# A change to a kernel

A Trainium2 kernel in raw Bass. Each change is traced through the code before it is run; then its result is given, and at the end why.

## The inputs

From the reference program:

~~~python
D_MODEL = 1024
BATCH = 1
SEQ = 1024
DEPTH = 1
DEC_BATCH = 8
DEC_SEQ = 8
PAST_LEN = 256
PAGE_SIZE = 128
HEAD_DIM = 64
N_HEADS = D_MODEL // HEAD_DIM
H_A = (3 * N_HEADS) // 8
G_B = N_HEADS // 4
H_C = N_HEADS - H_A - G_B
W_A = H_A * HEAD_DIM
W_B = G_B * HEAD_DIM
W_C = H_C * HEAD_DIM
MIX_WIDTH = W_A + W_B + W_C
GDN_CONV = 4
GDN_CHUNK = 64
CHUNK = 128
FOX_QBLOCK = 128
D_FF = 2816
FFN_CONV = 3
N_IN = 4 * W_A + 2 * H_A + 2 * W_B + 3 * W_C + H_C
EPS = 1e-6
NEG_INF = -1e30
kernel_name = 'hymba_gdn_gmlp_fox_convffn_step'
~~~

The reference program's inputs, by name, type and shape:

~~~text
x_prompt: float32 [1, 1024, 1024]
x_sample: float32 [8, 8, 1024]
state_gdn_conv: float32 [1, 8, 3, 1152]
state_gdn_S: float32 [1, 8, 6, 64, 64]
cache_fox_k: float32 [1, 20, 128, 6, 64]
cache_fox_v: float32 [1, 20, 128, 6, 64]
cache_fox_logf: float32 [1, 20, 128, 6]
state_ffn_conv: float32 [1, 8, 2, 5632]
page_table: int32 [8, 2]
c_prompt: float32 [1, 1024]
c_sample: float32 [8, 1024]
w_ada: float32 [1, 1024, 6144]
b_ada: float32 [1, 6144]
g_pre_mix: float32 [1, 1024]
g_post_mix: float32 [1, 1024]
g_pre_ffn: float32 [1, 1024]
g_post_ffn: float32 [1, 1024]
w_in: float32 [1, 1024, 3218]
w_out: float32 [1, 1024, 1024]
gdn_conv_w: float32 [1, 4, 1152]
gdn_A_log: float32 [1, 6]
gdn_dt_bias: float32 [1, 6]
gdn_norm_g: float32 [1, 64]
chunk_ln_g: float32 [1, 256]
chunk_ln_b: float32 [1, 256]
chunk_w_s: float32 [1, 4, 128, 128]
chunk_b_s: float32 [1, 4, 128]
fox_f_bias: float32 [1, 6]
w_up: float32 [1, 1024, 5632]
ffn_conv_w: float32 [1, 3, 5632]
w_down: float32 [1, 2816, 1024]
~~~

## The kernel

This version passes the check below. Parts that the changes do not touch are left out, as marked.

~~~python
from contextlib import ExitStack
import concourse.bass as bass
import numpy as np
from concourse import mybir
F32 = mybir.dt.float32
BF16 = mybir.dt.bfloat16
F32R = mybir.dt.float32r
I32 = mybir.dt.int32
ACT = mybir.ActivationFunctionType
ALU = mybir.AluOpType
AX = mybir.AxisListType
P = 128
D = 1024
KD = D // P
SEQ = 1024
NT = SEQ // P
NBATCH = 8
SSEQ = 8
NSAMP = NBATCH * SSEQ
TOK = SEQ + NSAMP
HD = 64
H_A, G_B, H_C = 6, 4, 6
# ... lines 23 to 39 left out
COLS = tuple((c, min(THIRD, TOK - c)) for c in range(0, TOK, THIRD))
REST = SEQ - 2 * THIRD
TM_PARTS = ((W_A, 2 * W_B), (0, W_A), (W_A + 2 * W_B, W_C))
# ... lines 43 to 49 left out
C_CAUS = C_ROW48 + H_C * SSEQ
C_BLK = C_CAUS + SSEQ
C_HALF = C_BLK + NBATCH
C_COMB = C_HALF + 2
C_SEL9 = C_COMB + 5 * H_A
C_END = C_SEL9 + NSEQ
D_SEL = 0
D_LVL = D_SEL + 2 * H_A * P
# ... lines 58 to 64 stand in the diff
    i, j = np.arange(P)[:, None], np.arange(P)[None, :]
    c[:, C_ID:C_ID + P] = i == j
    c[:, C_TRI:C_TRI + P] = j >= i
    c[:, C_TRI8:C_TRI8 + NSAMP] = ((j >= i) & (j // SSEQ == i // SSEQ))[:, :NSAMP]
    for q in range(4):
        for h in range(H_A):
            o = C_PAIR + (h // 2) * P + (h % 2) * HD
            c[32 * q + h, o:o + HD] = 1
# ... lines 73 to 88 left out
R_BETA, R_LNQ, R_LNK, R_LNB, R_GC, R_ND, R_REST = 0, H_A, 2 * H_A, 3 * H_A, 32, 64, 96
COMBINED = (((R_BETA, 1.0),),
            ((R_GC, -1.0), (R_LNK, -0.5)),
            ((R_GC, 1.0), (R_LNB, 1.0), (R_LNK, -0.5)),
            ((R_GC, 1.0), (R_LNQ, -0.5)),
            ((R_REST, 1.0), (R_LNK, -0.5)))
def delta_constants():
    c = np.zeros((P, D_END), np.float32)
# ... lines 97 to 105 stand in the diff
    c[:, D_BD:D_BD + P] = i // 16 == j // 16
    c[:, D_MASK:D_MASK + P] = np.where(j >= i, 0.0, NEG)
    c[:, D_MASK + P:D_MASK + 2 * P] = np.where(j > i, 0.0, NEG)
    i, j = i[:NSAMP], j[:, :NSAMP]
    same = i // SSEQ == j // SSEQ
    c[:NSAMP, D_MASK8:D_MASK8 + NSAMP] = np.where((j >= i) & same, 0.0, NEG)
    c[:NSAMP, D_MASK8 + NSAMP:D_MASK8 + 2 * NSAMP] = np.where((j > i) & same, 0.0, NEG)
    return c
def reset_rows():
    r = np.ones((2 * H_A, TOK), np.float32)
# ... lines 116 to 120 left out
    def __init__(self, eng, sem, base=0):
        self.eng, self.sem, self.base, self.n = eng, sem, base, 0
    def link(self, ins, K=None):
# ... lines 124 to 132 left out
    for sem, n in waits:
        eng.wait_ge(sem, n)
def after(eng, sem, n):
    if not (isinstance(n, int) and n <= 0):
        eng.wait_ge(sem, n)
# ... lines 138 to 143 left out
    def sem(name, ahead=0):
        taken.append(nc.alloc_semaphore(name=name))
        if ahead:
            nc.sync.sem_inc(taken[-1], ahead)
        return taken[-1]
    return sem
def flat(ap):
    return ap.rearrange("p a n -> p (a n)")
# ... lines 152 to 171 left out
def token_projection(nc, ctx, K):
    with ExitStack() as own:
        sem = stage_semaphores(nc, own)
        sb = lambda n, s, d=F32: own.enter_context(nc.sbuf_tensor(n, s, d))
# ... lines 176 to 222 left out
        ln_chain, ln_var, ln_v, ln_r, vln_set, mix_mm, ob_chain, ob_set, gate_set, half_set, ws_set, cv_out = (
            sem("tp_" + n) for n in "ln_chain ln_var ln_v ln_r vln_set mix_mm ob_chain ob_set gate_set half_set ws_set cv_out".split())
# ... lines 225 to 230 left out
        def _(sp):
# ... lines 232 to 239 left out
            def raw_load(r):
                s, i = r // 4, r % 4
                c0, n = TM_PARTS[s]
# ... lines 243 to 245 left out
                sp.dma_start(raw[:, r % 2, :, 0:n], K.w_tm_d[:, 2 * i:2 * i + 2, c0:c0 + n]).then_inc(raw_in[r % 2], 16)
# ... lines 247 to 305 left out
        def _(pool):
# ... lines 307 to 324 left out
            def lo(t):
                pool.wait_ge(hi_set, t + 1)
                pool.tensor_tensor(K.h_lo[:, :, cols(t)], hs[:, :, 0:ROWS[t]], K.h_hi[:, :, cols(t)], ALU.subtract).then_inc(lo_set, 1)
# ... lines 328 to 333 left out
            def split(r):
                s, i = r // 4, r % 4
                n = TM_PARTS[s][1]
                pool.wait_ge(whi_set, r + 1)
                pool.tensor_tensor(weights(s)[:, 1, 2 * i:2 * i + 2], raw[:, r % 2, :, 0:n], weights(s)[:, 0, 2 * i:2 * i + 2],
                                   ALU.subtract).then_inc(wlo_p, 1)
# ... lines 340 to 356 left out
        def _(pe):
# ... lines 358 to 402 left out
            def mix(t):
                n = ROWS[t]
                if t == 0:
                    pe.wait_ge(ws_set, 2)
                pe.wait_ge(vln_set, t + 1)
                after(pe, ob_set, t)
                for g in range(G_B):
                    w = wsT[:, g, :] if n == P else wsT8[:, g, :]
                    last = pe.matmul(psM[0:n, g * HD:(g + 1) * HD], w, uv[0:n, t % 2, W_B + g * HD:W_B + (g + 1) * HD],
                                     start=True, stop=True)
                last.then_inc(mix_mm, 1)
# ... lines 414 to 423 left out
            for k in range(STEPS):
# ... lines 425 to 427 left out
                if 1 <= k <= NTT:
                    mix(k - 1)
# ... lines 430 to 434 left out
        def _(act):
# ... lines 436 to 438 left out
            def norm(t):
# ... lines 440 to 443 left out
                act.activation(xt[0:n, t % 2], xt[0:n, t % 2], ACT.Copy, scale=ss[0:n, t % 2, 2:3]).then_inc(xn_set, 1)
            def collect(g):
                act.wait_ge(mod_mm, 2 * g + 2)
                after(act, comb_mm, g - 1)
                act.activation(part[:, g % 2], psP[:], ACT.Copy).then_inc(part_set, 1)
            def split(r):
                s, i = r // 4, r % 4
                n = TM_PARTS[s][1]
                act.wait_ge(raw_in[r % 2], 16 * (r // 2 + 1))
                if s == 2:
                    act.wait_ge(z_mm, NTT)
                act.activation(weights(s)[:, 0, 2 * i:2 * i + 2], raw[:, r % 2, :, 0:n], ACT.Copy).then_inc(whi_set, 1)
            def hi(t):
                act.wait_ge(h_set, t + 1)
                act.activation(K.h_hi[:, :, cols(t)], hs[:, :, 0:ROWS[t]], ACT.Copy).then_inc(hi_set, 1)
            def result(k):
# ... lines 460 to 468 left out
                else:
                    after(act, v_out[t % 2], 32 * (t // 2))
                    act.activation(vs[0:n, t % 2], z, ACT.Copy).then_inc(z_out, 1)
# ... lines 472 to 491 left out
        def _(dve):
# ... lines 493 to 502 left out
            def split(r):
                s, i = r // 4, r % 4
                n = TM_PARTS[s][1]
                dve.wait_ge(whi_set, r + 1)
                dve.tensor_tensor(weights(s)[:, 1, 2 * i:2 * i + 2], raw[:, r % 2, :, 0:n], weights(s)[:, 0, 2 * i:2 * i + 2],
                                  ALU.subtract).then_inc(wlo_d, 1)
# ... lines 509 to 534 left out
            def layernorm(t):
# ... lines 536 to 540 left out
                ln.link(dve.tensor_scalar(v, v, mv[0:n, 0:1], mv[0:n, 3:4], ALU.subtract, ALU.mult))
                ln.link(dve.tensor_tensor(v, v, lng[0:n], ALU.mult))
                dve.tensor_tensor(v, v, lnb[0:n], ALU.add).then_inc(vln_set, 1)
            def gated(t):
# ... lines 545 to 548 left out
                dve.wait_ge(mix_mm, t + 1)
# ... lines 550 to 578 left out
def feature_projection(nc, ctx, K):
    with ExitStack() as own:
        sem = stage_semaphores(nc, own)
        sb = lambda n, s, d=F32: own.enter_context(nc.sbuf_tensor(n, s, d))
# ... lines 583 to 588 left out
        yb = sb("fp_y", [P, 3, TOK])
        sq = sb("fp_sq", [P, TOK])
        rb = sb("fp_r", [2, TOK])
        ln = sb("fp_ln", [2 * H_A, TOK])
# ... lines 593 to 598 left out
        reset = sb("fp_reset", [P, TOK])
        rowx = sb("fp_rowx", [P, TOK])
        rowe = sb("fp_rowe", [P, TOK])
        logf = sb("fp_logf", [P, TOK])
        ps = [own.enter_context(nc.psum_tensor(f"fp_ps{i}", [P, 3, 512], F32)) for i in range(2)]
# ... lines 604 to 617 left out
        PIECES = ((0, 512), (512, 512), (SEQ, NSAMP))
# ... lines 619 to 621 left out
        def _(sp):
# ... lines 623 to 628 left out
            sp.dma_start(K.vx[0:NSAMP, NT], K.scr_v[SEQ:TOK]).then_inc(v_in, 16)
# ... lines 630 to 659 left out
        def _(pe):
            def norm(a, p):
                c, w = PIECES[p]
# ... lines 663 to 704 left out
            for j in range(PAIRS):
                w = K.cst[32:32 + H_A, C_PAIR + j * P:C_PAIR + (j + 1) * P]
                pe.matmul(psR[:, 16 * j:16 * j + NT], w, K.rows[32:32 + H_A, P - 1:SEQ:P], start=True, stop=True)
                last = pe.matmul(psR[:, 16 * j + 8:16 * j + 16], w, K.rows[32:32 + H_A, SEQ + SSEQ - 1:TOK:SSEQ],
# ... lines 709 to 711 left out
        def _(pool):
# ... lines 713 to 718 left out
            def split(i):
                pool.wait_ge(w_hi_set, i + 1)
                after(pool, fm_mm, i - 1)
                pool.tensor_tensor(w_lo[:, i % 2], wf[:, i % 2], w_hi[:, i % 2], ALU.subtract).then_inc(w_lo_set, 1)
# ... lines 723 to 735 left out
        def _(act):
            act.wait_ge(zero_set, 3)
            def split(i):
                act.wait_ge(w_in[i % 2], 16 * (i // 2 + 1))
                after(act, fm_mm, i - 1)
                act.activation(w_hi[:, i % 2], wf[:, i % 2], ACT.Copy).then_inc(w_hi_set, 1)
            def thirds(dst, bank):
                return ((dst[:, 0:2 * THIRD].rearrange("p (a n) -> p a n", a=2), bank[:, 0:2, 0:THIRD]),
                        (dst[:, 2 * THIRD:SEQ], bank[:, 2, 0:REST]))
            def evict(i):
# ... lines 746 to 749 left out
                for o, z in thirds(zp[:, k, TAPS_A - 1:], ps[1 - k]):
                    act.activation(o, z, ACT.Copy)
                act.activation(zs[:, k, :, TAPS_A - 1:], ps[1 - k][:, 2, REST:REST + NSAMP].rearrange("p (b s) -> p b s", s=SSEQ),
                               ACT.Copy).then_inc(fm_out, 1)
# ... lines 754 to 769 left out
            act.activation(K.rows[0:32, SEQ:TOK], sample[0:32], ACT.Sigmoid)
            for o, z in thirds(x, ps[0]):
                act.activation(o, z, ACT.Identity, bias=bias[:, 0:1])
            chain.link(act.activation(x[:, SEQ:TOK], sample, ACT.Identity, bias=bias[:, 0:1]))
# ... lines 774 to 786 left out
            for c in range(FT_C):
# ... lines 788 to 793 left out
                for o, z in thirds(K.qkc[:, c], ps[i % 2]):
                    act.activation(o, z, ACT.Copy, scale=scale)
                act.activation(K.qkc[:, c, SEQ:TOK], ps[i % 2][:, 2, REST:REST + NSAMP], ACT.Copy, scale=scale).then_inc(fm_out, 1)
# ... lines 797 to 803 left out
        def _(dve):
            dve.wait_ge(small_in, 80)
            def conv(i):
# ... lines 807 to 809 left out
                ys = yb[:, i % 3, SEQ:TOK].rearrange("p (b s) -> p b s", s=SSEQ)
# ... lines 811 to 827 left out
            def norm(a):
                after(dve, r_out, 16 * a)
                for p, (c, w) in enumerate(PIECES):
# ... lines 831 to 840 left out
            chain.link(dve.scalar_tensor_tensor(logf[64:96], x[64:96], 0.0, e[64:96], ALU.min, ALU.subtract))
            chain.link(dve.scalar_tensor_tensor(logf[0:32], x[0:32], 0.0, e[0:32], ALU.min, ALU.subtract))
# ... lines 843 to 849 left out
            dve.tensor_tensor(K.rows[96:96 + H_A, 0:SEQ].rearrange("p (t n) -> p t n", n=P),
                              g[:, :, P - 1:P].broadcast_to([H_A, NT, P]), g, ALU.subtract)
            g = K.rows[r, SEQ:TOK].rearrange("p (t n) -> p t n", n=SSEQ)
            chain.link(dve.tensor_tensor(K.rows[96:96 + H_A, SEQ:TOK].rearrange("p (t n) -> p t n", n=SSEQ),
                                         g[:, :, SSEQ - 1:SSEQ].broadcast_to([H_A, NBATCH, SSEQ]), g, ALU.subtract))
# ... lines 855 to 862 left out
def forgetting_attention(nc, ctx, K):
    with ExitStack() as own:
        sem = stage_semaphores(nc, own)
        sb = lambda n, s, d=F32: own.enter_context(nc.sbuf_tensor(n, s, d))
# ... lines 867 to 916 left out
        def spread(eng, n):
# ... lines 918 to 925 left out
            else:
                eng.activation(dst, src, ACT.Copy).then_inc(pt_act, 1)
        def output(eng, q, hh):
# ... lines 929 to 931 left out
            if eng is nc.scalar:
                eng.wait_ge(pv_mm, 2 * q + hh + 1)
                eng.activation(K.h_hi[at], src, ACT.Copy).then_inc(o_act, 1)
            else:
                eng.wait_ge(o_act, 2 * q + hh + 1)
                eng.tensor_tensor(K.h_lo[at], src, K.h_hi[at], ALU.subtract).then_inc(o_dve, 1)
# ... lines 938 to 976 left out
        def _(pe):
# ... lines 978 to 1045 left out
            pe.matmul(psO[1][0:R, 0:NSAMP], K.cst[64:64 + H_C, C_ROW48:C_ROW48 + R], K.rows[64:64 + H_C, SEQ:TOK], start=True, stop=True)\
# ... lines 1047 to 1058 left out
        def _(act):
# ... lines 1060 to 1067 left out
            def spread_c(b):
                act.wait_ge(ca_t, b + 1)
                after(act, ca_v, b)
                for ps, rows in free:
                    act.activation(ptc[rows, 0:NPAGE], ps[rows, 0:NPAGE * R].rearrange("p (c r) -> p c r", c=NPAGE), ACT.Copy)\
                        .then_inc(ca_pt, 1)
                act.activation(ptc[0:SSEQ, NPAGE], psO[1][0:SSEQ, NPAGE * R:(NPAGE + 1) * R], ACT.Copy).then_inc(ca_pt, 1)
# ... lines 1075 to 1091 left out
            for ps, rows in free:
                act.activation(K.h_hi[rows, 5:8, SEQ:TOK], ps[rows, OUT:512].rearrange("p (j t) -> p j t", j=PAIRS), ACT.Copy)\
                    .then_inc(ca_hi, 1)
        @block.vector
        def _(dve):
# ... lines 1097 to 1115 left out
            def decay_c(b):
                dve.wait_ge(page_in[b % 2], LOADS * (b // 2 + 1))
                chain.link(dve.tensor_tensor_scan(dn[:, b % 2, 0:PAST], one, dn[:, b % 2, 0:PAST], 0.0, ALU.mult, ALU.subtract))
# ... lines 1119 to 1156 left out
            for e, (ps, rows) in enumerate(free):
                dve.wait_ge(ca_hi, e + 1)
                dve.tensor_tensor(K.h_lo[rows, 5:8, SEQ:TOK], ps[rows, OUT:512].rearrange("p (j t) -> p j t", j=PAIRS),
                                  K.h_hi[rows, 5:8, SEQ:TOK], ALU.subtract).then_inc(ca_lo, 1)
def delta_rule(nc, ctx, K):
    with ExitStack() as own:
        sem = stage_semaphores(nc, own)
        sb = lambda n, s, d=F32: own.enter_context(nc.sbuf_tensor(n, s, d))
        H, G3, NP, NG = H_A, 3, NT + 1, (NT + 2) // 2
        SEQ_OF = [NT] + list(range(NT))
        SIZE = [NSAMP] + [P] * NT
# ... lines 1168 to 1177 stand in the diff
        bv = sb("dr_bv", [P, NP, H, HD])
        bm = sb("dr_bm", [96, 2, 16, 16])
        bt = sb("dr_bt", [96, NG, 16, 16])
        btT = sb("dr_btT", [96, 2, 16, 16])
        bx = sb("dr_bx", [96, 256])
        td = sb("dr_td", [P, NP, 2, H, 16])
        T = sb("dr_T", [P, 2, H, P])
        TT = sb("dr_TT", [P, 2, H, P])
        X = sb("dr_X", [P, H, P])
        ot = sb("dr_ot", [P, 2, H, P])
        R = sb("dr_R", [P, H, HD])
        oq = sb("dr_oq", [P, H, HD])
        vn = sb("dr_vn", [P, H, HD])
        osb, oo, sq = (stg[:, k, 2 * PAIRS:FT_A, :].rearrange("p w (a d) -> p (w a) d", a=2) for k in range(3))
        tok = sb("dr_tok", [P, 2, W_A + W_B])
        ss = sb("dr_ss", [P, 3, H])
        mhalf = sb("dr_mhalf", [P, H])
        S = sb("dr_S", [P, PAIRS, HD])
        S2 = sb("dr_S2", [P, PAIRS, HD])
        S0 = sb("dr_S0", [P, PAIRS, NBATCH, HD])
        pick = dc[0:NSAMP, D_SEL:D_SEL + 2 * NBATCH * HD].rearrange("p (w b d) -> p w b d", w=2, b=NBATCH)
        kqT = dc[:, D_SEL + 2 * NBATCH * HD:D_SEL + 2 * NBATCH * HD + PAIRS * 2 * NSAMP].rearrange("p (j w t) -> p j w t", j=PAIRS, w=2)
        bank = [own.enter_context(nc.psum_tensor(f"dr_ps{i}", [P, 512], F32)) for i in range(8)]
# ... lines 1201 to 1206 stand in the diff
        (ex_set, ex0_set, x_mm, x_set, y_mm, t_set, tt_set, tt6_set, kq_mm, r_set, r_chain, oq_set, vn_mm, vn_set, s_mm, o_mm,
         s2_set, s_set, osb_set, sq_set, red_set, rn_chain, rn_set, oo_set, og_set, ot_mm, h_set, hh_set) = (
            sem("dr_" + n) for n in ("ex_set ex0_set x_mm x_set y_mm t_set tt_set tt6_set kq_mm r_set r_chain oq_set vn_mm vn_set s_mm "
                                     "o_mm s2_set s_set osb_set sq_set red_set rn_chain rn_set oo_set og_set ot_mm h_set hh_set").split())
        sk_mm, sk_set, pick_set, st_mm, s0_scaled, s0_set, s_out = (
            sem("dr_" + n) for n in "sk_mm sk_set pick_set st_mm s0_scaled s0_set s_out".split())
        g_in, la_out, la_in = ([sem(f"dr_{n}{k}") for k in range(3)] for n in ("g_in", "la_out", "la_in"))
        m_in, tok_in = ([sem(f"dr_{n}{k}") for k in range(2)] for n in ("m_in", "tok_in"))
# ... lines 1215 to 1223 left out
        def substitute(eng, g):
            nb = H * blocks(GROUP[g][0]) * len(GROUP[g])
# ... lines 1226 to 1230 left out
            for r in range(15):
# ... lines 1232 to 1236 left out
                chain.link(eng.tensor_tensor(rest, rest, x, ALU.subtract))
# ... lines 1238 to 1241 left out
        def _(sp):
            sp.dma_start(dc[:], K.dcst_d).then_inc(dc_in, 16)
            def load(i):
                n, c0 = SIZE[i], START[i]
                after(sp, g_mm, 4 * (i - 2))
                sp.dma_start(stg[:, i % 3, :, 0:n], K.scr_qkv[:, :, c0:c0 + n]).then_inc(g_in[i % 3], 16)
# ... lines 1248 to 1252 left out
            def gather(g):
                after(sp, sub_set, g - 1)
                row = 0
                for i in GROUP[g]:
                    sp.wait_ge(la_out[i % 3], 32 * (i // 3 + 1))
                    nb = H * blocks(i)
                    sp.dma_start(bm[row:row + nb, g % 2], K.la_blocks(i, SIZE[i])).then_inc(m_in[g % 2], 16)
                    row += nb
            def solved(g):
                sp.wait_ge(sub_set, g + 1)
                nb = blocks(GROUP[g][0])
                rows, o = H * nb * len(GROUP[g]), 8 * H * GROUP[g][0]
# ... lines 1265 to 1267 left out
            def spread(g):
                sp.wait_ge(t_out[g], 32)
                for i in GROUP[g]:
                    n, nb = SIZE[i], blocks(i)
                    for w in range(2):
                        src = K.scr_T[w, i, 0:H * nb].rearrange("(h b) (r c) -> h b r c", h=H, r=16)
                        sp.dma_start(td[0:n, i, w], src.rearrange("h b r c -> (b r) h c")).then_inc(td_in[g], 16)
            def again(i):
                n, c0 = SIZE[i], START[i]
# ... lines 1277 to 1283 left out
                sp.dma_start(stg[:, i % 3, 0:2 * PAIRS, 0:n], K.scr_qkv[:, 0:2 * PAIRS, c0:c0 + n]).then_inc(g_in[i % 3], 16)
                for a in (1, 0):
                    sp.dma_start(la[0:n, i % 3, :, a, 0:n], K.la_at(i, n, a)).then_inc(la_in[i % 3], 16)
            def gates(i):
                n, c0 = SIZE[i], START[i]
# ... lines 1289 to 1291 left out
                sp.dma_start(tok[0:n, i % 2], K.scr_tok[c0:c0 + n]).then_inc(tok_in[i % 2], 16)
# ... lines 1293 to 1318 left out
            for i in range(4, NP):
                again(i)
                gates(i - 1)
            gates(NP - 1)
            sp.wait_ge(s0_set, PAIRS)
            sp.dma_start(K.s_S, S0[:]).then_inc(s_out, 16)
            sp.wait_ge(s_set, NP)
            sp.dma_start(K.p_S, S[:]).then_inc(s_out, 16)
# ... lines 1327 to 1332 stand in the diff
            pool.wait_ge(bt_init, 1)
            for g in range(NG):
                pool.memset(bt[:, g].rearrange("p r c -> p (r c)")[:, 0:256:17], 1.0).then_inc(bt_init, 1)
            pool.wait_ge(init, 1)
            pool.wait_ge(dc_in, 16)
            def expand(i, w):
                n, nb = SIZE[i], blocks(i)
                dst = (T, TT)[w][0:n, i % 2, :, 0:n].rearrange("p h (b c) -> p h b c", c=16)
                src = td[0:n, i, w].unsqueeze(2).broadcast_to([n, H, nb, 16])
                mask = dc[0:n, D_BD:D_BD + n].rearrange("p (b c) -> p b c", c=16).unsqueeze(1).broadcast_to([n, H, nb, 16])
                pool.wait_ge(td_in[group_of[i]], 32 * len(GROUP[group_of[i]]))
                return pool.tensor_tensor(dst, src, mask, ALU.mult)
            def masked(i, l):
                mask = dc[:, D_LVL + l * P:D_LVL + (l + 1) * P].unsqueeze(1).broadcast_to([P, H, P])
# ... lines 1347 to 1366 left out
            def gate(i):
# ... lines 1368 to 1370 left out
                pool.tensor_tensor(flat(oo[0:n]), flat(oo[0:n]), tok[0:n, i % 2, 0:W_A], ALU.mult).then_inc(og_set, 1)
# ... lines 1372 to 1395 left out
        @block.tensor
        def _(pe):
            def turn_kv(i):
                n = SIZE[i]
                pe.wait_ge(g_in[i % 3], 16 * (i // 3 + 1))
                for w, ps in ((1, bank_k), (2, bank_v)):
                    after(pe, kv_out, 2 * (i - 1) + w)
# ... lines 1403 to 1410 stand in the diff
                    ps = Q[e, x]
                    pe.matmul(ps[0:n, 0:2 * nh * n], id16[0:n, 0:n], mask[:, 0:2 * nh, :], start=True, stop=False)
                    for y in range(nh):
# ... lines 1414 to 1421 stand in the diff
                n = SIZE[i]
                seen = set()
                for x, y in ((0, 0), (0, 1), (1, 0)):
                    for e in range(2):
                        h, r = 4 * x + 2 * y + e, half[e]
                        b = 2 * x + e
                        if b not in seen:
                            pe.wait_ge(e_set, exp_count(i, b))
                            seen.add(b)
                        ins = pe.matmul(Q[e, x][0:n, 2 * y * n:2 * (y + 1) * n], stg[r, i % 3, PAIRS + h // 2, 0:n],
                                        stg[r, i % 3, h // 2:2 * PAIRS:PAIRS, 0:n], start=True, stop=True)
# ... lines 1433 to 1438 stand in the diff
                decays(i)
                if i + 1 < NP:
                    turn_kv(i + 1)
                grams(i)
            def x_of(i, l, g):
                p = i - 1
                if l == 0:
# ... lines 1446 to 1453 left out
                for x in range(G3):
                    h = 2 * x + g
                    if l < 2:
                        last = pe.matmul(A[g][:, x * P:(x + 1) * P], ot[:, l, h, :], T[:, i % 2, h, :], start=True, stop=True)
                    else:
                        last = pe.matmul(A[g][HD:P, x * HD:(x + 1) * HD], la[0:HD, i % 3, h, 1, HD:P], T[0:HD, i % 2, h, 0:HD],
                                         start=True, stop=True)
                last.then_inc(x_mm, 1)
            def y_of(i, l, g):
# ... lines 1463 to 1468 left out
                if l < 2:
                    for x in range(G3):
                        h = 2 * x + g
                        last = pe.matmul(A[g][:, x * P:(x + 1) * P], TT[:, i % 2, h, :], X[:, h, :], start=True, stop=True)
                    last.then_inc(y_mm, 1)
                for x in range(G3):
                    h = 2 * x + g
                    if l < 2:
                        last = pe.matmul(B[g][:, x * P:(x + 1) * P], X[:, h, :], TT[:, i % 2, h, :], start=True, stop=True)
                    else:
                        last = pe.matmul(B[g][0:HD, x * HD:(x + 1) * HD], X[HD:P, h, 0:HD], TT[HD:P, i % 2, h, HD:P],
# ... lines 1480 to 1495 left out
            def new_values(i):
# ... lines 1497 to 1506 left out
                for h in range(H):
                    last = pe.matmul(ps[0:n, h * HD:(h + 1) * HD], TT[0:n, i % 2, h, 0:n], R[0:n, h, :], start=True, stop=True)
                last.then_inc(vn_mm, 1)
            def outputs(i):
# ... lines 1511 to 1513 left out
                if i:
# ... lines 1515 to 1517 left out
                    for h in range(H):
# ... lines 1519 to 1522 left out
                for h in range(H):
                    last = pe.matmul(ps[0:n, h * HD:(h + 1) * HD], la[0:n, i % 3, h, 0, 0:n], vn[0:n, h, :], start=True, stop=True)
                last.then_inc(o_mm, 1)
            def turn_out(i):
# ... lines 1527 to 1530 left out
                for j in range(PAIRS):
                    pe.transpose(C[0][:, j * n:(j + 1) * n], flat(oo[0:n])[:, j * P:(j + 1) * P], K.ident[0:n, 0:n])
# ... lines 1533 to 1553 left out
            def sample_update():
                n = NSAMP
                pe.wait_ge(oq_set, 1)
                for h in range(H):
                    pe.wait_ge(pick_set, h + 1)
                    last = pe.matmul(C[h // 2][half[h % 2], :], ko[0:n, 0, h, :], flat(pick[:, h % 2]), start=True, stop=True)
# ... lines 1560 to 1591 left out
                    y_of(i + 1, 1, 0)
                turn_out(i - 1)
                if more:
                    y_of(i + 1, 1, 1)
                    x_of(i + 1, 2, 0)
                    x_of(i + 1, 2, 1)
                    y_of(i + 1, 2, 0)
                    y_of(i + 1, 2, 1)
# ... lines 1600 to 1605 stand in the diff
            act.activation(mk16[:, 2:4], dc[:, D_MASK:D_MASK + 2 * P].rearrange("p (a t) -> p a t", a=2), ACT.Copy)
# ... lines 1607 to 1612 stand in the diff
                    act.wait_ge(la_out[i % 3], 32 * (i // 3))
                for b, (e, x, nh) in enumerate(BANK):
                    act.wait_ge(e_mm, 4 * i + b + 1)
                    for y in range(nh):
                        h = 4 * x + 2 * y + e
                        act.activation(la[0:n, i % 3, h, :, 0:n],
                                       Q[e, x][0:n, 2 * y * n:2 * (y + 1) * n].rearrange("p (a t) -> p a t", a=2), ACT.Exp,
                                       bias=K.tm[0:n, t, H + h:H + h + 1]).then_inc(e_set, 1)
            def x_out(i, l, g):
                p = i - 1
                act.wait_ge(x_mm, 6 * p + 2 * l + g + 1)
                if l < 2:
                    ins = act.activation(X[:, g::2, :], A[g][:, 0:G3 * P].rearrange("p (h c) -> p h c", h=G3), ACT.Copy)
                else:
                    ins = act.activation(X[HD:P, g::2, 0:HD], A[g][HD:P, 0:G3 * HD].rearrange("p (h c) -> p h c", h=G3), ACT.Copy)
                ins.then_inc(x_set, 1)
            def tt6(i, g):
                p = i - 1
                act.wait_ge(y_mm, 10 * p + 8 + g + 1)
                act.activation(TT[0:HD, i % 2, g::2, HD:P], B[g][0:HD, 0:G3 * HD].rearrange("p (h c) -> p h c", h=G3), ACT.Copy,
                               scale=-1.0).then_inc(tt6_set, 1)
            def values(i):
# ... lines 1635 to 1637 left out
                if i == 1:
                    act.wait_ge(pick_set, H)
                act.activation(flat(vn[0:n]), (C[2] if i else C[3])[0:n, 0:W_A], ACT.Copy).then_inc(vn_set, 1)
# ... lines 1641 to 1645 left out
            def mixed(i):
                n, c0 = SIZE[i], START[i]
                act.wait_ge(ot_mm, i + 1)
                act.activation(K.h_hi[:, 0:3, c0:c0 + n], C[0][:, 0:3 * n].rearrange("p (j c) -> p j c", j=3), ACT.Copy).then_inc(hh_set, 1)
                act.activation(K.h_hi[:, 3:5, c0:c0 + n], C[1][:, 0:2 * n].rearrange("p (j c) -> p j c", j=2), ACT.Copy).then_inc(hh_set, 1)
            act.wait_ge(sk_mm, 1)
            act.activation(kqT[:], C[0][:, 0:PAIRS * 2 * NSAMP].rearrange("p (j w t) -> p j w t", j=PAIRS, w=2), ACT.Copy)\
# ... lines 1653 to 1682 left out
        def _(dve):
            rc = Chain(dve, r_chain)
            def by_head(ap, n):
                return ap.unsqueeze(2).broadcast_to([n, H, HD])
            def prepare(i):
                n, t = SIZE[i], SEQ_OF[i]
                dve.wait_ge(kv_mm, 2 * i + 1)
                dve.tensor_tensor(ko[0:n, i], bank_k[0:n, 0:W_A].rearrange("p (h d) -> p h d", h=H),
                                  by_head(K.ec[0:n, t, 2 * H:3 * H], n), ALU.mult).then_inc(kv_out, 1)
                dve.wait_ge(kv_mm, 2 * i + 2)
                dve.tensor_tensor(bv[0:n, i], bank_v[0:n, 0:W_A].rearrange("p (h d) -> p h d", h=H),
                                  by_head(K.tm[0:n, t, 0:H], n), ALU.mult).then_inc(kv_out, 1)
                for b, (e, x, nh) in enumerate(BANK):
                    dve.wait_ge(g_mm, 4 * i + b + 1)
                    hs = slice(4 * x + e, 4 * x + 2 * nh, 2)
# ... lines 1698 to 1703 stand in the diff
                p = i - 1
                dve.wait_ge(y_mm, 10 * p + 4 * l + 2 * g + 1)
                a, b = (x[g][:, 0:G3 * P].rearrange("p (h c) -> p h c", h=G3) for x in (A, B))
                dve.tensor_tensor(T[:, i % 2, g::2], T[:, i % 2, g::2], a, ALU.subtract).then_inc(t_set, 1)
                dve.wait_ge(y_mm, 10 * p + 4 * l + 2 * g + 2)
                dve.tensor_tensor(TT[:, i % 2, g::2], TT[:, i % 2, g::2], b, ALU.subtract).then_inc(tt_set, 1)
            def residual(i):
                n, t = SIZE[i], SEQ_OF[i]
                ak, aq = K.ec[0:n, t, 0:H], K.ec[0:n, t, H:2 * H]
# ... lines 1713 to 1718 left out
                else:
                    last = dve.tensor_tensor(R[0:n], C[1][0:n, 0:W_A].rearrange("p (h d) -> p h d", h=H), by_head(ak, n), ALU.mult)
                rc.link(last)
                dve.tensor_tensor(R[0:n], bv[0:n, i], R[0:n], ALU.subtract).then_inc(r_set, 1)
# ... lines 1723 to 1726 left out
                else:
                    last = dve.tensor_tensor(oq[0:n], C[2][0:n, 0:W_A].rearrange("p (h d) -> p h d", h=H), by_head(aq, n), ALU.mult)
# ... lines 1729 to 1734 left out
            def out(i):
# ... lines 1736 to 1740 left out
                dve.tensor_tensor(flat(osb[0:n]), flat(oq[0:n]), (C[2] if i else C[3])[0:n, 0:W_A], ALU.add).then_inc(osb_set, 1)
            def mixed(i):
                n, c0 = SIZE[i], START[i]
                for w, (a, b) in enumerate(((0, 3), (3, 5))):
                    dve.wait_ge(hh_set, 2 * i + w + 1)
                    dve.tensor_tensor(K.h_lo[:, a:b, c0:c0 + n], C[w][:, 0:(b - a) * n].rearrange("p (j c) -> p j c", j=b - a),
                                      K.h_hi[:, a:b, c0:c0 + n], ALU.subtract).then_inc(h_set, 1)
# ... lines 1748 to 1751 left out
            def sums(i):
# ... lines 1753 to 1755 left out
                dve.tensor_reduce(ss[0:n, 0], sq[0:n], AX.X, ALU.add).then_inc(red_set, 1)
# ... lines 1757 to 1761 left out
            for h in range(H):
# ... lines 1763 to 1791 left out
def output_projection(nc, ctx, K):
    with ExitStack() as own:
        sem = stage_semaphores(nc, own)
        sb = lambda n, s, d=F32: own.enter_context(nc.sbuf_tensor(n, s, d))
# ... lines 1796 to 1836 left out
        def _(pool):
# ... lines 1838 to 1847 left out
            def lo(t):
                pool.wait_ge(hi_set, t + 1)
                pool.tensor_tensor(K.h_lo[:, :, cols(t)], hf[:, :, 0:ROWS[t]], K.h_hi[:, :, cols(t)], ALU.subtract).then_inc(lo_set, 1)
# ... lines 1851 to 1881 left out
        def _(act):
            def step(t):
# ... lines 1884 to 1891 left out
                act.activation(xn[0:n, k], x1[0:n, k], ACT.Copy, scale=ss[0:n, k, 6:7]).then_inc(xn_set, 1)
            def hi(t):
                act.wait_ge(h2_set, t + 1)
                act.activation(K.h_hi[:, :, cols(t)], hf[:, :, 0:ROWS[t]], ACT.Copy).then_inc(hi_set, 1)
            for kk in range(KD):
                act.wait_ge(raw_in[kk % 2], 16 * (kk // 2 + 1))
                act.activation(wo[:, 0, kk], raw[:, kk % 2], ACT.Copy).then_inc(whi_set, 1)
# ... lines 1899 to 1906 left out
        def _(dve):
            for kk in range(KD):
                dve.wait_ge(whi_set, kk + 1)
                dve.tensor_tensor(wo[:, 1, kk], raw[:, kk % 2], wo[:, 0, kk], ALU.subtract).then_inc(wlo_set, 1)
# ... lines 1911 to 1942 left out
def ffn_up(nc, ctx, K, yT):
    with ExitStack() as own:
        sem = stage_semaphores(nc, own)
        sb = lambda n, s, d=F32: own.enter_context(nc.sbuf_tensor(n, s, d))
# ... lines 1947 to 1953 left out
        cb = sb("fu_cb", [P, TOK])
# ... lines 1955 to 1957 left out
        ps = [own.enter_context(nc.psum_tensor(f"fu_ps{i}", [P, 3, 512], F32)) for i in range(2)]
# ... lines 1959 to 2002 left out
        def _(pool):
            for k in range(2):
                pool.memset(zp[:, k, 0:TAPS_F - 1], 0.0).then_inc(zero_set, 1)
            def split(i, k):
                pool.wait_ge(w_hi_set, i + 1)
                after(pool, mm, i - 1)
                pool.tensor_tensor(w_lo[:, k], wu[:, k], w_hi[:, k], ALU.subtract).then_inc(w_lo_set, 1)
            def tile(i, k):
# ... lines 2011 to 2015 left out
                pool.tensor_copy(flat(pst[:, bass.ds(i, 1)]), zp[:, k, SEQ:SEQ + TAPS_F - 1]).then_inc(copied, 1)
# ... lines 2017 to 2029 left out
        def _(act):
            act.wait_ge(zero_set, 2)
            def split(i, k):
                act.wait_ge(w_in[k], 8 * (i - k) + 16)
                after(act, mm, i - 1)
                act.activation(w_hi[:, k], wu[:, k], ACT.Copy).then_inc(w_hi_set, 1)
            def evict(i, k):
# ... lines 2037 to 2039 left out
                act.activation(zp[:, k, TAPS_F - 1:TAPS_F - 1 + 2 * THIRD].rearrange("p (a n) -> p a n", a=2),
                               ps[k][:, 0:2, 0:THIRD], ACT.Copy)
                act.activation(zp[:, k, TAPS_F - 1 + 2 * THIRD:], ps[k][:, 2, 0:REST], ACT.Copy)
                act.activation(zs[:, k, :, TAPS_F - 1:], ps[k][:, 2, REST:REST + NSAMP].rearrange("p (b s) -> p b s", s=SSEQ),
                               ACT.Copy).then_inc(out, 1)
            def gelu(j):
                act.wait_ge(conv_set, 2 * j + 2)
                act.activation(flat(yT[:, bass.ds(j, 1)]), flat(yT[:, bass.ds(j, 1)]), ACT.Gelu_apprx_tanh).then_inc(gelu_set, 1)
# ... lines 2048 to 2059 left out
        def _(dve):
            dve.wait_ge(small_in, 32)
            def conv(j, k):
# ... lines 2063 to 2065 left out
                yp = flat(y[:, :, 0:SEQ])
                ys = y[:, :, SEQ:TOK].rearrange("p a (b s) -> p (a b) s", s=SSEQ)
                dve.wait_ge(out, i + 1)
                dve.wait_ge(halo, i + 1)
                for tap in range(TAPS_F):
                    w = flat(cw[:, bass.ds(i, 1), tap:tap + 1])
# ... lines 2072 to 2083 left out
            def pair(j):
# ... lines 2085 to 2088 left out
                y = flat(yT[:, bass.ds(j, 1)])
# ... lines 2090 to 2093 left out
def ffn_down(nc, ctx, K, yT):
    with ExitStack() as own:
        sem = stage_semaphores(nc, own)
        sb = lambda n, s, d=F32: own.enter_context(nc.sbuf_tensor(n, s, d))
# ... lines 2098 to 2112 left out
        ps = [own.enter_context(nc.psum_tensor(f"fd_ps{i}", [P, D], F32)) for i in range(TP)]
# ... lines 2114 to 2160 left out
        def _(pool):
            pool.memset(mhalf[:], -0.5).then_inc(half_set, 1)
            pool.wait_ge(half_set, 1)
            def part(f, k, g, p):
                w = width(p)[0]
                after(pool, mm, g - 1)
                pool.tensor_copy(y_hi[:, k, 0:w], flat(yT[:, bass.ds(f, 1), p * W:p * W + w])).then_inc(y_hi_set, 1)
# ... lines 2168 to 2202 left out
        def _(act):
            def part(f, k, g, p):
                act.wait_ge(w_in[k], 8 * (g - k) + 16)
                after(act, mm, g - 1)
                act.activation(w_hi[:, k], wd[:, k], ACT.Copy).then_inc(w_hi_set, 1)
# ... lines 2208 to 2224 left out
        def _(dve):
            def part(f, k, g, p):
# ... lines 2227 to 2229 left out
                dve.tensor_tensor(y_lo[:, k, 0:w], flat(yT[:, bass.ds(f, 1), p * W:p * W + w]), y_hi[:, k, 0:w], ALU.subtract)
                dve.wait_ge(w_hi_set, g + 1)
                dve.tensor_tensor(w_lo[:, k], wd[:, k], w_hi[:, k], ALU.subtract).then_inc(lo_set, 1)
# ... lines 2233 to 2249 left out
def build(nc, A, O):
    K = Kernel()
    with ExitStack() as ctx:
        sb = lambda stack, n, s, d=F32, side="left": stack.enter_context(nc.sbuf_tensor(n, s, d, side=side))
        sem = lambda n: ctx.enter_context(nc.semaphore(n))
        K.x, K.cT, K.w_ada, K.b_ada, K.cst_d, K.gpre_d = A["x"], A["cT"], A["w_ada"], A["b_ada"], A["cst"], A["gpre"]
        K.dcst_d = A["dcst"]
        K.w_tm_d, K.gn_d, K.lng_d, K.lnb_d, K.wsT_d, K.wsT8_d, K.bs_d = (A[n] for n in "w_tm gn lng lnb wsT wsT8 bs".split())
        K.w_fm_d, K.gprev_d, K.gconv_d, K.bias_d, K.reset_d = (A[n] for n in "w_fm gprev gconv bias reset".split())
        K.page_table, K.ckT, K.cv, K.clf, K.s0_d = (A[n] for n in "page_table ckT cv clf s0".split())
        K.w_out_d, K.gpost_d, K.w_up_d, K.fprev_d, K.fconv_d, K.w_down_d = (
            A[n] for n in "w_out gpost w_up fprev fconv w_down".split())
        K.y, K.v_out, K.chunk_v, K.p_gconv, K.s_gconv, K.k_out, K.logf_out, K.p_S, K.s_S, K.p_fconv, K.s_fconv = (
            O[n] for n in "y v chunk_v p_gconv s_gconv k logf p_S s_S p_fconv s_fconv".split())
        K.scr = nc.dram_tensor("scr_mod", (NSEQ, 6 * D), F32).ap()
        K.scr_x = nc.dram_tensor("scr_x1", (TOK, D), F32).ap()
        K.scr_tok = nc.dram_tensor("scr_tok", (TOK, W_A + W_B), F32).ap()
        K.scr_qkv = nc.dram_tensor("scr_qkv", (P, FT_A, TOK), F32).ap()
        scr_la = nc.dram_tensor("scr_la", (NT + 1, 2, H_A * (P * P + P)), F32).ap()
        K.la_at = lambda i, n, a: head_squares(scr_la[i, a], n)
        K.la_blocks = lambda i, n: diagonal_blocks(scr_la[i, 1], n)
        K.scr_T = nc.dram_tensor("scr_T", (2, NT + 1, 8 * H_A, 256), F32).ap()
        K.scr_v = nc.dram_tensor("scr_v", (TOK, W_C), F32).ap()
        K.scr_nd = nc.dram_tensor("scr_nd", (H_C, SEQ), F32).ap()
        K.cst_in = sem("cst_in")
        with ExitStack() as mixer, ExitStack() as up:
            K.h_hi, K.h_lo = (sb(up, n, [P, KD, TOK], F32R) for n in ("h_hi", "h_lo"))
# ... lines 2277 to 2283 left out
            with ExitStack() as mix:
                K.rows = sb(mix, "rows", [P, TOK])
                K.tm = sb(mix, "tm", [P, NT + 1, 5 * H_A])
                K.ec = sb(mix, "ec", [P, NT + 1, 3 * H_A])
                K.gl = sb(mix, "gl", [P, PAIRS, 16])
                with ExitStack() as group_c:
                    K.vx = sb(group_c, "vx", [P, NT + 1, W_C])
                    K.qkc = sb(group_c, "qkc", [P, FT_C, TOK])
# ... lines 2292 to 2296 left out
            with ExitStack() as ffn:
                yT = sb(ffn, "yT", [P, KF, TOK], side="right")
# ... lines 2299 to 2306 left out
    rows = ap[0:H_A * (n // 16) * step].rearrange("(q x) -> q x", x=step)[:, 0:16 * n]
    return rows.rearrange("q (r y) -> q r y", r=16)[:, :, 0:16]
OUTS = {
    "y": (TOK, D), "v": (TOK, W_C), "chunk_v": (NSAMP, W_B), "p_gconv": (P, FT_A, TAPS_A - 1),
    "s_gconv": (P, FT_A, NBATCH, TAPS_A - 1), "k": (P, PAIRS, TOK), "logf": (H_C, TOK), "p_S": (P, PAIRS, HD),
    "s_S": (P, PAIRS, NBATCH, HD), "p_fconv": (P, 2 * KF, TAPS_F - 1), "s_fconv": (P, 2 * KF, NBATCH, TAPS_F - 1),
}
def kernel(**inputs):
# ... lines 2315 to 2318 left out
    part = lambda v: v.reshape(-1, P).T
# ... lines 2320 to 2329 left out
    bs[:, 0], bs[:NSAMP, 1] = a["chunk_b_s"][0].T, np.tile(a["chunk_b_s"][0][:, :SSEQ].T, (NBATCH, 1))
# ... lines 2331 to 2333 left out
    before = lambda s: np.ascontiguousarray(s.reshape(*s.shape[:2], -1, P).transpose(3, 2, 0, 1))
# ... lines 2335 to 2369 left out
    rows = lambda v: v.transpose(2, 1, 0).reshape(1, 1, v.shape[2], -1)
    srows = lambda v: v.transpose(2, 3, 1, 0).reshape(1, NBATCH, v.shape[3], -1)
    back = lambda v: v.reshape(*v.shape[:-1], KF, 2, P).swapaxes(-3, -2).reshape(v.shape)
    k = r["k"].transpose(2, 1, 0).reshape(TOK, H_C, HD)
    v = r["v"].reshape(TOK, H_C, HD)
    lf = r["logf"].T
# ... lines 2376 to 2386 left out
~~~

## The check

Each version is built for the chip and then run in the instruction-level simulator with its race detector on. The run must end, and the outputs must be finite and agree with the reference within bounds. A version can fail by a data race, a semaphore race, a deadlock, NaN or inf, wrong values, a read of memory that it has not written, or a refusal by the build. The simulator fills memory that was never written with NaN and refuses most reads of bytes that still belong to an earlier tile.

## Change 1, to the kernel above

~~~diff
--- before.py
+++ after.py
@@ -58,7 +58,8 @@
 D_BD = D_LVL + 2 * P
 D_MASK = D_BD + P
 D_MASK8 = D_MASK + 2 * P
-D_END = D_MASK8 + 2 * NSAMP
+D_MIX = D_MASK8 + 2 * NSAMP
+D_END = D_MIX + 2 * H_A
 def constants():
     c = np.zeros((P, C_END), np.float32)
     c[:, C_MASK:C_MASK + P] = np.where(np.arange(P)[None, :] <= np.arange(P)[:, None], 0.0, NEG)
@@ -97,9 +98,11 @@
     i, j = np.arange(P)[:, None], np.arange(P)[None, :]
     for h in range(H_A):
         for a, terms in enumerate((COMBINED[3], COMBINED[2])):
+            for q in range(3):
+                o = D_SEL + (2 * h + a) * P
+                c[32 * q + 2 * h + a, o:o + P] = 1
             for r, w in terms:
-                o = D_SEL + (2 * h + a) * P
-                c[r + h, o:o + P] = w
+                c[r + h, D_MIX + 2 * h + a] = w
     for n in range(2):
         s = 16 << n
         c[:, D_LVL + n * P:D_LVL + (n + 1) * P] = ((j // s) % 2 == 1) & (i // s == j // s - 1)
@@ -1168,10 +1171,14 @@
         START = [t * P for t in SEQ_OF]
         GROUP = [[0]] + [[2 * g - 1, 2 * g] for g in range(1, NG)]
         BANK = ((0, 0, 2), (1, 0, 2), (0, 1, 1), (1, 1, 1))
+        SPLIT = 64 + 2 * H
+        PIECES = ((SEQ, NSAMP), (0, 512), (512, 512))
         dc = sb("dr_cst", [P, D_END])
         id16 = sb("dr_id16", [P, P], BF16)
         mk16 = sb("dr_mk16", [P, 4, P], BF16)
         mk8 = sb("dr_mk8", [NSAMP, 4, NSAMP], BF16)
+        parts = sb("dr_parts", [SPLIT, TOK], BF16)
+        mid = sb("dr_mid", [2 * H, 512], BF16)
         stg = sb("dr_stg", [P, 3, FT_A, P])
         la = sb("dr_la", [P, 3, H, 2, P])
         ko = sb("dr_ko", [P, NP, H, HD])
@@ -1201,6 +1208,10 @@
         Q = {(0, 0): bank[0], (1, 0): bank[1], (0, 1): bank[2], (1, 1): bank[3]}
         bank_k, bank_v = bank[4], bank[5]
         A, B = bank[0:2], bank[2:4]
+        mixed_in = (bank[0], bank[6], bank[7])
+        sel16 = flat(X[0:SPLIT]).bitcast(BF16).rearrange("p (x t) -> p x t", x=2 * H)
+        less = flat(T[0:2 * H, 1])
+        mix_mm, sel_set, p_hi, p_less, p_mid, p_lo, p_out, p_zero = (sem("dr_" + n) for n in "mix_mm sel_set p_hi p_less p_mid p_lo p_out p_zero".split())
         C = bank[4:8]
         (dc_in, s0_in, init, m16_set, kv_mm, kv_out, e_mm, e_set, g_mm, la_set, sub_chain, sub_set, bt_init) = (
             sem("dr_" + n) for n in "dc_in s0_in init m16_set kv_mm kv_out e_mm e_set g_mm la_set sub_chain sub_set bt_init".split())
@@ -1327,6 +1338,7 @@
             sp.wait_ge(s_out, 32)
         @block.gpsimd
         def _(pool):
+            pool.memset(parts[:], 0.0).then_inc(p_zero, 1)
             pool.memset(mhalf[:], -0.5).then_inc(init, 1)
             pool.memset(S[:], 0.0).then_inc(s_set, 1)
             pool.memset(bt[:], 0.0).then_inc(bt_init, 1)
@@ -1403,8 +1415,17 @@
                     for j in range(PAIRS):
                         last = pe.transpose(ps[0:n, j * P:(j + 1) * P], stg[:, i % 3, w * PAIRS + j, 0:n], K.ident)
                     last.then_inc(kv_mm, 1)
+            def mix(p):
+                c, w = PIECES[p]
+                pe.matmul(mixed_in[p][0:2 * H, 0:w], dc[:, D_MIX:D_MIX + 2 * H], K.rows[:, c:c + w], start=True, stop=True).then_inc(mix_mm, 1)
             def decays(i):
                 n, c0 = SIZE[i], START[i]
+                if i == 0:
+                    pe.wait_ge(sel_set, 1)
+                if i in (0, 1, 5):
+                    pe.wait_ge(p_out, (1, 2, 2, 2, 2, 3)[i])
+                    pe.wait_ge(p_lo, (1, 2, 2, 2, 2, 3)[i])
+                    pe.wait_ge(p_hi, (1, 2, 2, 2, 2, 3)[i])
                 mask = mk16 if n == P else mk8
                 for b, (e, x, nh) in enumerate(BANK):
                     after(pe, la_set, 4 * (i - 1) + b + 1)
@@ -1414,8 +1435,7 @@
                         h = 4 * x + 2 * y + e
                         for a in range(2):
                             c = (2 * y + a) * n
-                            o = D_SEL + (2 * h + a) * P
-                            last = pe.matmul(ps[0:n, c:c + n], dc[:, o:o + n], K.rows[:, c0:c0 + n], start=False,
+                            last = pe.matmul(ps[0:n, c:c + n], sel16[:, 2 * h + a, 0:n], parts[:, c0:c0 + n], start=False,
                                              stop=(y == nh - 1 and a == 1))
                     last.then_inc(e_mm, 1)
             def grams(i):
@@ -1433,6 +1453,8 @@
                         if (x, y) != (0, 0):
                             ins.then_inc(g_mm, 1)
             pe.wait_ge(dc_in, 16)
+            for p in range(3):
+                mix(p)
             pe.wait_ge(m16_set, 1)
             turn_kv(0)
             for i in range(NP):
@@ -1600,6 +1622,14 @@
             turn_out(NP - 1)
         @block.scalar
         def _(act):
+            def high(p):
+                c, w = PIECES[p]
+                act.wait_ge(mix_mm, p + 1)
+                if p == 0:
+                    act.wait_ge(p_zero, 1)
+                act.activation(parts[0:2 * H, c:c + w], mixed_in[p][0:2 * H, 0:w], ACT.Copy).then_inc(p_hi, 1)
+                act.wait_ge(p_mid, p + 1)
+                act.activation(parts[32:32 + 2 * H, c:c + w], mid[:, 0:w], ACT.Copy).then_inc(p_out, 1)
             act.wait_ge(dc_in, 16)
             act.activation(id16[:], K.ident, ACT.Copy)
             act.activation(mk16[:, 0:2], dc[:, D_MASK:D_MASK + 2 * P].rearrange("p (a t) -> p a t", a=2), ACT.Copy)
@@ -1607,6 +1637,10 @@
             act.activation(mk8[:, 0:2], dc[0:NSAMP, D_MASK8:D_MASK8 + 2 * NSAMP].rearrange("p (a t) -> p a t", a=2), ACT.Copy)
             act.activation(mk8[:, 2:4], dc[0:NSAMP, D_MASK8:D_MASK8 + 2 * NSAMP].rearrange("p (a t) -> p a t", a=2), ACT.Copy)\
                 .then_inc(m16_set, 1)
+            high(0)
+            act.activation(sel16[:], dc[0:SPLIT, D_SEL:D_SEL + 2 * H * P].rearrange("p (x t) -> p x t", x=2 * H), ACT.Copy).then_inc(sel_set, 1)
+            high(1)
+            high(2)
             for i in range(NP):
                 n, t = SIZE[i], SEQ_OF[i]
                 if i >= 3:
@@ -1698,6 +1732,18 @@
                     d = la[0:n, i % 3, hs, :, 0:n]
                     dve.tensor_tensor(d, Q[e, x][0:n, 0:2 * nh * n].rearrange("p (h a t) -> p h a t", h=nh, a=2), d, ALU.mult)\
                         .then_inc(la_set, 1)
+            def split(p):
+                c, w = PIECES[p]
+                after(dve, p_lo, p)
+                dve.wait_ge(p_hi, p + 1)
+                dve.tensor_tensor(less[:, 0:w], mixed_in[p][0:2 * H, 0:w], parts[0:2 * H, c:c + w], ALU.subtract).then_inc(p_less, 1)
+                dve.wait_ge(p_less, p + 1)
+                after(dve, p_out, p)
+                dve.tensor_copy(mid[:, 0:w], less[:, 0:w]).then_inc(p_mid, 1)
+                dve.wait_ge(p_mid, p + 1)
+                dve.tensor_tensor(parts[64:SPLIT, c:c + w], less[:, 0:w], mid[:, 0:w], ALU.subtract).then_inc(p_lo, 1)
+            for p in range(3):
+                split(p)
             for i in range(NP):
                 prepare(i)
             def t_of(i, l, g):
~~~

### Trace

1. Hunks in order.
   - Constants: `D_MIX` starts after `D_MASK8`, and `D_END` grows by 12 columns.
   - `delta_constants`: the `D_SEL` block becomes 0/1 selectors on rows `32*q + 2*h + a`, and the weights move to column `D_MIX + 2*h + a`.
   - Allocation: `parts` is [76, 1088] BF16 and `mid` is [12, 512] BF16.
   - Aliases: `mixed_in` is banks 0, 6, 7; `sel16` lies over `X`; `less` lies over `T[0:12, 1]`. Eight semaphores are new.
   - Pool: one memset of `parts`.
   - PE: `mix(p)` three times, new waits in `decays`, and BF16 operands in place of `dc` and `K.rows`.
   - ACT: `high(p)` and the copy into `sel16`.
   - DVE: `split(p)` before `prepare`.

2. Are the constants the same linear map? For h=5, a=1, the old column block `D_SEL + 11*128` held rows 32+5 (1.0), 18+5 (1.0) and 12+5 (-0.5). Now column `D_MIX + 11` holds those weights, so `mix` gives output row 11 that combination over all tokens. The selector for x=11 has ones on rows 11, 43 and 75, and 75 < `SPLIT` = 76. For h=0, a=0 the rows are 0, 32, 64. The product `sel16[:, 2h+a, 0:n]` by `parts` broadcasts high+mid+low of row 2h+a to n output rows. That equals the old result up to rounding.

3. Precision. `high` rounds to BF16, `less` is the FP32 remainder, `mid` is its BF16 value, and the third part is `less - mid` in BF16. Three parts of 8 significant bits cover about 24 bits, and each selector is exactly 1. The scalar and vector engines compute in FP32, and the PE accumulates in FP32. The old accumulation group already mixed the BF16 `id16`/`mask` product with these terms. No loss near a tolerance appears.

4. Shapes. `X` is [128, 6, 128] FP32, so `flat(X[0:76])` has 768 words, or 1536 BF16 elements, which is 12×128 as `x=2*H` demands. `flat(T[0:12, 1])` is 12×768 and holds w ≤ 512. `dc[0:76, D_SEL:D_SEL+1536]` is 12×128. `parts[:, c0:c0+n]` has 76 partitions, matching `sel16`. `mix` writes 12 partitions by at most 512 FP32, exactly one bank.

5. Operand legality. ACT writes `parts[32:44]` from `mid` at partition 0; DVE writes `parts[64:76]` from `less` and `mid`, both at partition 0, so its two SBUF inputs share a quadrant. The first DVE subtract has one PSUM input and one SBUF input. Pool touches only SBUF. PE takes BF16 by BF16 in the selector product, and FP32 by FP32 in `mix`. PSUM is written only by PE here, so the narrow-write rule of the Trainium skill's PSUM page is not touched.

6. Who writes all 76 rows of `parts` before PE reads? Rows 12..31 and 44..63 come only from `pool.memset(parts[:], 0.0).then_inc(p_zero, 1)`. ACT has `act.wait_ge(p_zero, 1)` before its first write, then raises `p_hi`. DVE writes rows 64..75 after `dve.wait_ge(p_hi, p + 1)`, so memset, ACT and DVE are ordered. PE at i=0 waits for `p_out`, `p_lo` and `p_hi` ≥ 1, which covers the memset too.

7. Pieces against tiles. i=0 has c0=1024, n=64: piece 0, waits at 1. i=1 has c0=0 and i=4 has c0=384: piece 1 (0..511), waits at 2. i=5 has c0=512 and i=8 has c0=896: piece 2, with tuple entry `[5]` = 3. Every column range is waited for; i=2..4 and 6..8 are covered by earlier waits on the same PE queue.

8. Bank 0: can `decays(0)` overwrite the mixture while it is read? ACT reads it before `p_hi`=1; DVE reads it before `p_less`=1, then itself waits on that, and later raises `p_lo`. PE waits for `p_lo` ≥ 1 and `p_hi` ≥ 1 before the `id16` matmul. Closed. Do ACT and DVE collide in one bank? DVE reads `mixed_in[p]` only after `p_hi` = p+1, the completion of ACT's read of it. ACT's next read is another bank. PE writes banks 0, 6, 7 once each, and each reader follows its own `mix_mm` or `p_hi` value. Banks 6 and 7 are `C[2]`, `C[3]`; the printed uses come after the decay loop, and i=5 already waits for all three pieces. `turn_kv` uses banks 4 and 5.

9. `split` by hand. p=0: wait `p_hi` 1, write `less`, wait `p_less` 1, write `mid`, wait `p_mid` 1, write low, `p_lo`=1. p=1: waits `p_lo` 1 before rewriting `less`, and `p_out` 1 before rewriting `mid`, which ACT has read by then. p=2 is alike with 2. Each same-engine read-after-write has its semaphore, as the Trainium skill's vector page requires. Every new semaphore has increments from one engine only, so no wait has two possible sources.

10. Deadlock? PE issues all three mixtures after `dc_in`, before any wait on DVE or ACT. ACT `high(0)` needs `mix_mm` 1, `p_zero`, then `p_mid` 1; DVE supplies that after `p_hi` 1. `high(1)` and `high(2)` need only `mix_mm` and DVE. `m16_set` is raised before `high(0)`. PE in `decays(0)` waits on `sel_set`, raised after `high(0)`. `turn_kv(1)` waits for `kv_out` from `prepare(0)`, which follows `split(2)`; that needs ACT, and ACT's `high(2)` precedes its exponential loop and needs no decay. No cycle.

11. Alias `X`/`sel16`. ACT writes it and PE waits `sel_set`. `X` is next written by `x_out` on ACT, after the exponential loop waited for `e_mm` of i=8, the last PE read of `sel16`. Alias `T[.,1]`/`less`: pool's `expand(1, 0)` waits `td_in`, which follows `t_out`, `sub_set`, `m_in`, `la_out` and so DVE's `la_set` of `prepare(1)`. DVE is a strict FIFO, and those results follow `split(2)`. Lines 1347 to 1366 and the rest of the pool's order are not printed; the printed writers close it.

12. The `D_SEL` area of `dc` is later `pick` and `kqT`. Its new reader is ACT's `sel16` copy. `kqT` is written by ACT itself after `sk_mm`. The writer of `pick` is left out; anything on DVE after `prepare(8)` follows `g_mm`, which PE raises after `sel_set`.

13. Space in bytes per partition. Stage tensors: `dc` 9264, BF16 masks 1792, `parts` and `mid` 3200, `stg` 13824, `la` 18432, `ko` and `bv` 27648, `bm`, `bt`, `btT`, `bx` 10240, `td` 6912, `T` and `TT` 12288, `X` and `ot` 9216, `R`, `oq`, `vn` 4608, `tok` 5120, small 96, `S`, `S2`, `S0` 7680: 130320. Outer: `h_hi` and `h_lo` 69632, `rows` 4352, `tm`, `ec`, `gl` 1920: 75904. Together 206224 of about 212992. The printed fields of `cst` come to about 937 columns, 3748 bytes, leaving about 3020. Lines 2277 to 2283 are hidden, so the total cannot be finished; growth is 3248 bytes. This is the open risk.

14. Weighing. No ordering, value or legality fault was found. The riskiest new access is PE overwriting bank 0 in `decays(0)`, closed by `pe.wait_ge(p_lo, ...)` at 1. The only remaining doubt is an SBUF refusal from hidden tensors. The forecast is a pass.

Verdict before the run: it passes the check (chance of passing: 82 in 100).

### Result

The version passed the check. It also gave the right result on a Trainium2 chip.

## Why change 1 passed

A near version failed with a data race:

~~~text
RaceCondition: Single-core race (core 0)
WRITE(dr_T) without proper synchronization with prior op READ(dr_T) which is DVE instruction #646, but this WRITE is only synchronized with DVE instructions through #645.
Prior Instruction I-8644 : DVE TensorTensor wait:S[dr_p_mid]>=1 out=[dt.bfloat16@dr_parts_set+70656:[[1088, 12], [1, 64]]] in=[dt.float32@dr_T_set+768:[[1536, 12], [1, 64]], dt.bfloat16@dr_mid_set:[[512, 12], [1, 64]]] op=AluOpType.subtract  update:S[dr_p_lo]++1
[cut]
~~~

From that version to this one:

~~~diff
--- before.py
+++ after.py
@@ -1212,5 +1212,5 @@
         sel16 = flat(X[0:SPLIT]).bitcast(BF16).rearrange("p (x t) -> p x t", x=2 * H)
         less = flat(T[0:2 * H, 1])
-        mix_mm, sel_set, p_hi, p_less, p_mid, p_lo, p_out = (sem("dr_" + n) for n in "mix_mm sel_set p_hi p_less p_mid p_lo p_out".split())
+        mix_mm, sel_set, p_hi, p_less, p_mid, p_lo, p_out, p_zero = (sem("dr_" + n) for n in "mix_mm sel_set p_hi p_less p_mid p_lo p_out p_zero".split())
         C = bank[4:8]
         (dc_in, s0_in, init, m16_set, kv_mm, kv_out, e_mm, e_set, g_mm, la_set, sub_chain, sub_set, bt_init) = (
@@ -1339,4 +1339,5 @@
         @block.gpsimd
         def _(pool):
+            pool.memset(parts[:], 0.0).then_inc(p_zero, 1)
             pool.memset(mhalf[:], -0.5).then_inc(init, 1)
             pool.memset(S[:], 0.0).then_inc(s_set, 1)
@@ -1625,4 +1626,6 @@
                 c, w = PIECES[p]
                 act.wait_ge(mix_mm, p + 1)
+                if p == 0:
+                    act.wait_ge(p_zero, 1)
                 act.activation(parts[0:2 * H, c:c + w], mixed_in[p][0:2 * H, 0:w], ACT.Copy).then_inc(p_hi, 1)
                 act.wait_ge(p_mid, p + 1)
@@ -1732,4 +1735,5 @@
             def split(p):
                 c, w = PIECES[p]
+                after(dve, p_lo, p)
                 dve.wait_ge(p_hi, p + 1)
                 dve.tensor_tensor(less[:, 0:w], mixed_in[p][0:2 * H, 0:w], parts[0:2 * H, c:c + w], ALU.subtract).then_inc(p_less, 1)
~~~

The likeliest place to break is the reuse of `less`, one buffer over `T[0:12, 1]` for all three pieces. `split(p)` reads it last in the subtract that writes `parts[64:SPLIT]` and raises `p_lo`; `split(p+1)` then overwrites it. `after(dve, p_lo, p)` makes that write wait for the read to complete.

The near version lacks this wait. Its message names the prior read: the DVE subtract reading `dr_T` and `dr_mid`, 64 columns wide, so piece 0, updating `dr_p_lo`. The later write's text is cut; it is likely `split(1)`'s first subtract. At that point DVE had waited only through `p_mid`, hence "through #645" against a read in #646. The wait on `p_hi` for piece 1 does not imply the low subtract finished. The deciding rule, that DVE order alone does not clear a write after a read, comes from the message. The Trainium skill's vector page measures only same-engine read-after-write as unsafe, and no chip run of the near version is shown, so harm on the chip is not established.

The differing lines also add the Pool memset and `p_zero`. Rows 12..31 and 44..63 of `parts` have no other writer, yet PE reads all 76. Without them the zero selectors would meet unwritten bytes; that failure is not shown, since the race came first.

The trace in hindsight. Step 9 decided it: it closes the rewrite of `less` with `p_lo` 1 and of `mid` with `p_out` 1. Step 6 closes the unwritten rows through `p_zero`. The byte total of step 13, 206224 plus 3748 with growth 3248, recounts correctly. The pass settles its doubt about hidden tensors in lines 2277 to 2283, and settles for the checker the hidden Pool order of step 11 and the hidden writer of `pick` in step 12. Step 14 ranked bank 0 as riskiest; the near run broke at `less` instead, which step 9 had covered.

To carry over. When a loop of vector instructions reuses one scratch buffer, check that the first write of each trip waits for the completion of the previous trip's last read, even on the same engine, and that padding rows a matmul reads are written.
